# Hybrid transformer block with latent attention, Fourier mixing and layer normalisation

A Trainium2 kernel in Tile, and a series of changes to it. Each change is traced through the code, then its result is given.

The kernel projects 1024 tokens, mixes one branch with a Fourier transform, runs eight-head attention on the other and joins both in a gated output projection with layer normalisation. fp32 operands are split into a high and a low part, and `mm3` adds three matmul products per term. Attention covers 32 pairs of 128-query tiles against 1280 keys in a loop of 34 iterations: iteration n scores pair n+1, finishes the weights of pair n and multiplies pair n-2 by V. Scores lie in five PSUM banks beside three `tr` banks, and the tags `E`, `EH` and `ET` have three slots each. `tc.manual_schedule` keeps all five engines in the order that `SEQ` prints, while the semaphores between engines follow from the tile accesses.

## The inputs

The reference program's inputs, by name, type and shape:

~~~text
x: float32 [1, 1024, 1024]
c: float32 [1, 1024]
ctx: float32 [1, 256, 1024]
c_ctx: float32 [1024]
w_ada: float32 [1, 1024, 3072]
b_ada: float32 [1, 3072]
w_in: float32 [1, 1024, 1952]
b_in: float32 [1, 1952]
q_norm_g: float32 [1, 256]
w_q_up: float32 [1, 256, 768]
kv_norm_g: float32 [1, 128]
w_kv_up: float32 [1, 128, 1024]
w_fourier: float32 [1, 512, 512]
b_fourier: float32 [1, 512]
w_out: float32 [1, 1024, 1024]
b_out: float32 [1, 1024]
post_ln_g: float32 [1, 1024]
post_ln_b: float32 [1, 1024]
~~~

## The kernel

This version passes the check below. Parts that the changes do not touch are left out, as marked.

~~~python
import math
from contextlib import ExitStack
import numpy as np
import concourse.bass as bass
import concourse.tile as tile
from concourse import mybir
from concourse.masks import make_identity
from concourse._compat import with_exitstack
F32 = mybir.dt.float32
F32R = mybir.dt.float32r
F16 = mybir.dt.float16
I32 = mybir.dt.int32
AF = mybir.ActivationFunctionType
ALU = mybir.AluOpType
AX = mybir.AxisListType
ET = mybir.EngineType
PSUM = bass.MemoryType.PSUM
P = 128
D = 1024
T = 1024
TC = 256
HEADS = 8
QK = 96
EPS = 1e-6
ALPHA = 2.0 ** 0.25
SCALE = 1.0 / math.sqrt(QK)
NU4 = int('30')
PVT = '1' == '1'
RP = '0' == '1'
MAN = 'PVAGS'
ON_PE = {(n, 1) for n in range(0, 32, 2)}
KCUT = ((0, 1, 2, 3), (4, 5, 6, 7), (8, 9))
SEQ = "S0a S0b s x1' P0 l0' S0c ga m0 f P1 t0 h1' gv T1a' S1b Ra S1a Rv U1a' S1c T1b' T1c' x0 m1 t1 f U1b' U1c' s l1' ga gv h0".split()
PVL = eval('[[0,1,2,3,4],[5,6,7,8,9]]')
TABP = eval('(("to", 0),)')
HI_CUTS = (((0, 1280, 'a'),), ((0, 1280, 'a'),))
LO_CUTS = (((0, 1280, 'p'),), ((0, 1280, 'p'),))
RBE = 'p'
GME = 'p'
BIA = 'v'
SEQ2 = "S0a S0b s s x1' E P0 l0' S0c ga m0 f P1 E E t0 h1' gv T1a' S1b Ra S1a Rv U1a' S1c T1b' T1c' x0 m1 t1 f U1b' U1c' s s l1' ga gv h0 s s".split()
NSEQ2 = int('30')
NLAST = int('28')
HI_LAST = HI_CUTS
LO_LAST = LO_CUTS
INSIDE = (((4, 18, 20), (5, 22, 23), (6, 26, 26), (7, 28, 29)), ((0, 30, 31), (1, 31, 32)))
NHI = int('8')
EB = int('3')
FT = eval("{'k': [0, 0, 1], 'q': [1, 2], 'r': 4, 'p': [5, 5], 'v': [11, 14, 15, 16, 17], 'g': 18}")
ETB = int('3')
LAG = int('2')
EHB = int('3')
BP = False
BQ = {"0": False, "1": True, "v": "v"}['0']
BV = False
BACC = {'dynamic_dma_scratch_size': int('1024')}
LIFT = 15.0 * math.log(2.0)
@with_exitstack
def tile_hybrid_block(ctx: ExitStack, tc: tile.TileContext, a, out, dbg=None):
    nc = tc.nc
    const = ctx.enter_context(tc.tile_pool(name="const", bufs=1))
    big = ctx.enter_context(tc.tile_pool(name="big", bufs=NU4))
    small = ctx.enter_context(tc.tile_pool(name="small", bufs=2))
    def u4(shape, dt, name):
        return big.tile(shape, dt, tag="u4", name=name)
    def u5(shape, dt, name):
        return pools["e"].tile(shape, dt, tag="E", name=name, bufs=EB)
    pools = {}
    def tr(name):
        return pools["tr"].tile([P, 512], F32, tag="tr", name=name)
    def split(hi, lo, src, eng=None):
        nc.gpsimd.tensor_scalar(out=hi, in0=src, scalar1=1.0, scalar2=0.0, op0=ALU.mult, op1=ALU.add)
        (eng or nc.vector).tensor_tensor(out=lo, in0=src, in1=hi.bitcast(F32), op=ALU.subtract)
    rest = []
    def hi_v(hi, lo, src):
        nc.vector.tensor_scalar(out=hi, in0=src, scalar1=1.0, scalar2=0.0, op0=ALU.mult, op1=ALU.add)
        rest.append((hi, lo, src))
    def lo_v():
        hi, lo, src = rest.pop()
        nc.vector.tensor_tensor(out=lo, in0=src, in1=hi.bitcast(F32), op=ALU.subtract)
    def value(hi):
        return hi.bitcast(F32) if hi.dtype == F32R else hi
    def split_ps(hi, lo, ps, scale=None):
        if scale is None:
            nc.scalar.activation(out=hi, in_=ps, func=AF.Copy)
            nc.vector.tensor_tensor(out=lo, in0=ps, in1=value(hi), op=ALU.subtract)
        else:
# ... lines 88 to 90 left out
    def rsqrt(y, v, n):
        hv = small.tile([P, n], F32, tag="rs_v", name="rs_v")
        t = small.tile([P, n], F32, tag="rs_t", name="rs_t")
# ... lines 94 to 102 left out
    def ln_stats(mv, xt):
        st = small.tile([P, 2, 6], F32, tag="bn", name="bn")
        for i in range(2):
            nc.vector.bn_stats(out=st[:, i, :], in_=xt[:, i * 512:(i + 1) * 512])
        nc.vector.bn_aggr(out=mv, in_=st)
    def dump(name, ap):
        if dbg is not None and name in dbg:
            nc.sync.dma_start(out=dbg[name], in_=ap)
    def mm3(ps, pairs, start=True):
        n = len(pairs)
        for i, (sh, sl, mh, ml) in enumerate(pairs):
            nc.tensor.matmul(ps, lhsT=sh, rhs=mh, start=(start and i == 0), stop=False)
            nc.tensor.matmul(ps, lhsT=sh, rhs=ml, start=False, stop=False)
            nc.tensor.matmul(ps, lhsT=sl, rhs=mh, start=False, stop=(i == n - 1))
    cols = const.tile([P, 51], F32, name="cols")
    nc.sync.dma_start(out=cols, in_=a["cols"])
    cc, bada, bfm, qg, kg, bfo = (cols[:, c0:c1] for c0, c1 in ((0, 16), (16, 32), (32, 44), (44, 46), (46, 47), (47, 51)))
    lift = const.tile([P, 1], F32, name="lift")
    nc.vector.memset(lift, LIFT)
    eps = const.tile([P, 1], F32, name="eps")
    nc.vector.memset(eps, EPS)
    ident = const.tile([P, P], F32, name="ident")
    make_identity(nc, ident)
    sel4 = const.tile([P, 4], F32, name="sel4")
# ... lines 127 to 129 left out
    pools["tr"] = tr_ctx.enter_context(tc.tile_pool(name="ps_tr", bufs=3, space=PSUM, reuse_waits="tile"))
    pools["mm"] = ps_ctx.enter_context(tc.tile_pool(name="ps_mm", bufs=5, space=PSUM, reuse_waits="tile"))
    init = start_ctx.enter_context(tc.tile_pool(name="init", bufs=int("18"), reuse_waits="tile"))
    sc32 = init.tile([P, 8, 32], F32, tag="sc32", name="sc32", bufs=1)
    nc.vector.memset(sc32, 0.0)
    nc.scalar.activation(out=sc32[:, :, 0:2], in_=cc.rearrange("p (k t) -> p k t", t=2), func=AF.Silu)
    def i4(shape, name):
        return init.tile(shape, F32, tag="i4", name=name)
    def mm(name):
        return pools["mm"].tile([P, 512], F32, tag="mm", name=name)
    x_t = [None] * 8
    def load_x(t):
        x_t[t] = i4([P, D], f"x{t}")
        nc.sync.dma_start(out=x_t[t], in_=a["x"][t * P:(t + 1) * P, :])
    w_in = a["w_in"].rearrange("(k p) c -> p k c", p=P)
    class WBlock:
        def __init__(self, col, late=False):
            self.late, self.col, self.hi, self.lo, self.raw = late, col, [None] * 8, [None] * 8, [None] * 2
        def load(self):
            for kh in range(2):
                self.load_half(kh)
        def load_half(self, kh):
            raw = i4([P, 4, 256], f"wr{self.col}_{kh}") if self.late else u4([P, 4, 256], F32, f"wr{self.col}_{kh}")
            nc.sync.dma_start(out=raw, in_=w_in[:, 4 * kh:4 * kh + 4, self.col:self.col + 256])
            self.raw[kh] = raw
        def split(self, kh, act=False, k0=0, k1=4):
            if k0 == 0:
                self.parts = (u4([P, 4, 256], F32R, f"wh{self.col}_{kh}"),
                              u4([P, 4, 256], F32R, f"wl{self.col}_{kh}"))
            hi, lo = self.parts
            (split_ps if act else split)(hi[:, k0:k1], lo[:, k0:k1], self.raw[kh][:, k0:k1])
            for k in range(k0, k1):
                self.hi[4 * kh + k] = hi[:, k, :]
                self.lo[4 * kh + k] = lo[:, k, :]
    class WPack:
        def __init__(self, col):
            self.col, self.raw = col, {}
            self.blocks = [WBlock(col + 256 * b) for b in range(3)]
        def load(self, kh, i):
            raw = self.raw[kh, i] = u4([P, 4, 256], F32, f"wr{kh}{i}")
            for k in range(4):
                b0, b1 = max(0, 4 * i - 3 * k), min(3, 4 * i + 4 - 3 * k)
                if b0 < b1:
                    p0 = 3 * k + b0 - 4 * i
                    nc.sync.dma_start(out=raw[:, p0:p0 + b1 - b0, :].rearrange("p b c -> p (b c)"),
                                      in_=w_in[:, 4 * kh + k, self.col + 256 * b0:self.col + 256 * b1])
        def split(self, kh, i, how=None, p0=0, p1=4):
            if p0 == 0:
                self.parts = (u4([P, 4, 256], F32R, f"wh{kh}{i}"), u4([P, 4, 256], F32R, f"wl{kh}{i}"))
            hi, lo = self.parts
            (how or split)(hi[:, p0:p1], lo[:, p0:p1], self.raw[kh, i][:, p0:p1])
            for p in range(p0, p1):
                k, b = divmod(4 * i + p, 3)
                self.blocks[b].hi[4 * kh + k] = hi[:, p, :]
                self.blocks[b].lo[4 * kh + k] = lo[:, p, :]
    mod = const.tile([P, 8, 4], F32, name="mod")
    w_mod = a["w_ada"].rearrange("(k p) (s c) -> p k s c", p=P, s=3)
    GROUPS = [(i,) for i in range(8)]
# ... lines 188 to 198 left out
    def ada_mms(g):
# ... lines 200 to 206 left out
        row = small.tile([P, 256], F32, tag="h", name="row", bufs=4)
# ... lines 208 to 221 left out
    def norm_factors(tiles, which, mv=None):
        n = len(tiles)
        if mv is None:
            mv = small.tile([P, n, 2], F32, tag="mv", name=f"mv_{which}")
            for i, t in enumerate(tiles):
                ln_stats(mv[:, i, :], t)
        nm = small.tile([P, n], F32, tag="nm", name=f"nm_{which}")
        nc.vector.tensor_scalar_mul(nm, mv[:, :, 0], -1.0)
        rs = small.tile([P, n], F32, tag="rs", name=f"rs_{which}")
        rsqrt(rs, mv[:, :, 1], n)
        return nm, rs
    def layer_norm(tiles, which, engines=("v",)):
        layer_norm_apply(tiles, norm_factors(tiles, which), engines)
    def layer_norm_apply(tiles, factors, engines=("v",), cs=slice(0, D)):
        nm, rs = factors
        for i, t in enumerate(tiles):
            eng = {"v": nc.vector, "g": nc.gpsimd}[engines[i % len(engines)]]
            eng.tensor_scalar(out=t[:, cs], in0=t[:, cs], scalar1=nm[:, i:i + 1], scalar2=rs[:, i:i + 1],
                              op0=ALU.add, op1=ALU.mult)
    def modulate(tiles, dt, which, hi, lo):
# ... lines 242 to 245 left out
        h = small.tile([P, 512], F32, tag="h", name="h", bufs=4)
# ... lines 247 to 250 left out
    GATES = [(8, 1440, 0), (8, 1440 + 256, 1), (0, 416, 0), (0, 416 + 256, 1)]
# ... lines 252 to 254 left out
    def fm_mms(ps, w, m, half, ks, parts=range(3)):
        cs = slice(m * P, (m + 1) * P)
        for k in ks:
            h = hT[k, half]
            for p in parts:
                nc.tensor.matmul(ps, lhsT=(w.hi, w.lo, w.hi)[p][k][:, cs], rhs=h[:, p // 2],
                                 start=(k == 0 and p == 0), stop=(k == 7 and p == 2))
    fps, xps, xnT = {}, {}, {}
    def x_tr(half, dt, ts=range(4)):
        if ts[0] == 0:
            xps[half, dt] = tr(f"x{half}_{dt}")
        pt = xps[half, dt]
        for t in ts:
            nc.tensor.transpose(pt[:, t * P:(t + 1) * P], x_t[4 * half + t][:, dt * P:(dt + 1) * P], ident)
    def x_out(half, dt):
        if (half, dt // 2) not in xnT:
            shape, name = [P, 2, 512], f"xnT{half}{dt // 2}"
            xnT[half, dt // 2] = i4(shape, name) if half else u4(shape, F32, name)
        nc.scalar.activation(out=xnT[half, dt // 2][:, dt % 2], in_=xps[half, dt], func=AF.Copy)
    def xT(half, dt):
        x_tr(half, dt)
        x_out(half, dt)
    def h_tile(half, dt):
        if half == 1 and dt < NHI:
            hh = hT[dt, half] = init.tile([P, 2, 512], F32R, tag="i4", name=f"h{half}{dt}")
# ... lines 280 to 282 left out
        h = small.tile([P, 512], F32, tag="h", name="h", bufs=4)
# ... lines 284 to 286 left out
    def h_first(half, dt):
        hh = hT[dt, half] = u4([P, 2, 512], F32R, f"h{half}{dt}")
        xt, sc, sh = xps[half, dt], mod[:, dt, 2:3], mod[:, dt, 0:1]
        h = small.tile([P, 512], F32, tag="h", name="h", bufs=4)
        nc.scalar.activation(out=hh[:, 0], in_=xt, func=AF.Identity, scale=sc, bias=sh)
        nc.vector.tensor_scalar(out=h, in0=xt, scalar1=sc, scalar2=sh, op0=ALU.mult, op1=ALU.add)
        nc.vector.tensor_tensor(out=hh[:, 1], in0=h, in1=hh[:, 0].bitcast(F32), op=ALU.subtract)
    def fin(half, dt, gs, parts=range(3)):
        for g in gs:
            if dt == 0 and 0 in parts:
                name = f"fin{g}_{half}"
                fps[g, half] = mm(name) if g < 5 else tr(name)
            fm_mms(fps[g, half], wf[g // 2], g % 2, half, (dt,), parts)
# ... lines 300 to 315 left out
    gpart = const.tile([P, 512], F32, name="gpart")
    w_gate = {}
    dram = ctx.enter_context(tc.tile_pool(name="dram", bufs=1, space=bass.MemoryType.DRAM))
    gsum = dram.tile([2, 512], F32, name="gsum")
    def load_gate(ks):
        for k in ks:
            w_gate[k] = i4([P, 1024], f"wgate{k}")
            nc.sync.dma_start(out=w_gate[k], in_=a["w_ada"][k * P:(k + 1) * P, 2048:3072])
# ... lines 324 to 332 left out
    def gate_sums():
        t = small.tile([P, 512], F32, tag="h", name="gsum", bufs=4)
        for r in (0, 64):
            nc.sync.dma_start(out=t[r:r + 1, :], in_=gpart[r + 32:r + 33, :])
        for r in (0, 64):
            nc.vector.tensor_tensor(out=gpart[r:r + 1, :], in0=gpart[r:r + 1, :], in1=t[r:r + 1, :], op=ALU.add)
            nc.sync.dma_start(out=gsum[r // 64:r // 64 + 1, :], in_=gpart[r:r + 1, :])
# ... lines 340 to 350 left out
    def warm_up(n):
        for i in range(n):
            nc.tensor.matmul(warm_ps[:, 0:P], lhsT=ident, rhs=ident, start=True, stop=True)
    warm_ps = mm("warm_up")
    with tc.manual_schedule(engines={ET.PE, ET.SP, ET.DVE, ET.Pool}):
# ... lines 356 to 391 left out
        mv1 = small.tile([P, 4, 2], F32, tag="mv", name="mv_x1")
# ... lines 393 to 438 left out
    def load_wt():
        for k2 in range(4):
            raw = i4([P, 2, 416], f"wtr{k2}")
            nc.sync.dma_start(out=raw, in_=w_in[:, 2 * k2:2 * k2 + 2, 0:416])
            wtr.append(raw)
# ... lines 444 to 472 left out
    ssq = const.tile([P, 8], F32, name="ssq")
    ssk = const.tile([P, 10], F32, name="ssk")
    rq = const.tile([P, 8], F32, name="rq")
    rk = const.tile([P, 10], F32, name="rk")
    rcos = const.tile([P, 8, 32], F32, name="rcos")
    rsin = const.tile([P, 8, 32], F32, name="rsin")
    nc.sync.dma_start(out=rcos, in_=a["rcos"])
    nc.sync.dma_start(out=rsin, in_=a["rsin"])
    def rope(dst, src, cos, sin, n, eng):
        t2 = small.tile([P, n, 32], F32, tag=f"rope{n}", name="rope", bufs=2 if n == 2 else 3)
        eng.tensor_tensor(out=dst, in0=src, in1=cos, op=ALU.mult)
        for hf in range(2):
            o, s = slice(16 * hf, 16 * hf + 16), slice(16 - 16 * hf, 32 - 16 * hf)
            eng.tensor_tensor(out=t2[:, :, o], in0=src[:, :, s], in1=sin[:, :, o], op=ALU.mult)
        nc.gpsimd.tensor_tensor(out=dst, in0=dst, in1=t2, op=ALU.add)
# ... lines 488 to 491 left out
    def token_tile(t):
# ... lines 493 to 502 left out
        sq = small.tile([P, 512], F32, tag="h", name="sq", bufs=4)
        if t < 8:
            nc.scalar.activation(out=sq[:, 0:256], in_=pt_(t)[:, 0:256], func=AF.Square, accum_out=ssq[:, t:t + 1])
        nc.scalar.activation(out=sq[:, 0:128], in_=pt_(t)[:, 256:384], func=AF.Square, accum_out=ssk[:, t:t + 1])
    def normalise(t0, t1):
        ts = slice(t0, t1)
        if t0 < 8:
# ... lines 510 to 562 left out
    dft = const.tile([P, P], F32, name="dft")
# ... lines 564 to 583 left out
    WP = int('1')
# ... lines 585 to 587 left out
    def q_mms(t, hg):
        sl = slice(t * P, (t + 1) * P)
        ps = mm(f"qup{t}{hg}")
        cs = slice(384 * hg, 384 * hg + 384)
        mm3(ps[:, 0:384], [(qT_hi[k][:, sl], qT_lo[k][:, sl], wq[k][0][:, cs], wq[k][1][:, cs])
                           for k in range(2)])
        qps[t, hg] = ps
    def q_out(t, hg):
        ps = qps[t, hg]
        pv = ps[:, 0:384].rearrange("p (h d) -> p h d", d=QK)
        nc.scalar.activation(out=q_sb[hg][:, :, t, 0:64], in_=pv[:, :, 0:64], func=AF.Copy)
        rope(q_sb[hg][:, :, t, 64:96], pv[:, :, 64:96], rcos[:, t, :].unsqueeze(1).to_broadcast([P, 4, 32]),
             rsin[:, t, :].unsqueeze(1).to_broadcast([P, 4, 32]), 4, nc.vector)
    with tc.manual_schedule(engines={ET.PE}):
# ... lines 602 to 612 left out
        pools["e"] = mid_ctx.enter_context(tc.tile_pool(name="epool", bufs=2, reuse_waits="tile"))
        qpool = mid_ctx.enter_context(tc.tile_pool(name="qpool", bufs=2, reuse_waits="tile"))
        q_sb = [qpool.tile([P, 4, 8, QK], F32, tag="q", name=f"q_sb{i}") for i in range(2)]
# ... lines 616 to 642 left out
    split(wk[:, 0, :], wk[:, 1, :], wkr[:, 0, :])
    def ck(i, hl):
        if i < 8:
            return (ck_hi, ck_lo)[hl][:, i * P:(i + 1) * P]
        return ckc[:, hl, (i - 8) * P:(i - 7) * P]
    late = {"on": False, "a": [], "v": []}
    def on_act(f):
        late["a"].append(f) if late["on"] else f()
    def on_dve(f):
        late["v"].append(f) if late["on"] else f()
    def evac(hi, lo, ps, pool, scale=None):
# ... lines 654 to 665 left out
        t = small.tile([P, 512], F32, tag="h", name="sp", bufs=4)
# ... lines 667 to 686 left out
    V = {}
    def build_v(grp, i2, pool):
        if grp == 0 and i2 % 2 == 0:
            V[grp, i2 // 2] = u4([P, 2, 2, 4, 2, 64], F16, f"V{grp}{i2}")
        elif i2 == 0:
            v = qpool.tile([P, 5, 2, 4, 2, 64], F16, tag="q", name="V1")
            for i in range(0, 5, 2):
                V[grp, i // 2] = v[:, i:min(i + 2, 5)]
        pt = tr(f"v{grp}{i2}")
        for i in range(2):
            mm3(pt[:, 256 * i:256 * i + 256],
                [(ck(2 * i2 + i, 0), ck(2 * i2 + i, 1), wv[:, 0, 256 * grp:256 * grp + 256],
                  wv[:, 1, 256 * grp:256 * grp + 256])])
        vt = V[grp, i2 // 2][:, i2 % 2].rearrange("p i h l c -> p (i h) l c")
        evac(vt[:, :, 0, :], vt[:, :, 1, :], pt.rearrange("p (a c) -> p a c", c=64), pool)
    QTs = {}
    def build_qt(h, half, pool):
        pt = tr(f"qh{h}{half}")
        for i in range(4):
            nc.tensor.transpose(pt[0:QK, i * P:(i + 1) * P], q_sb[h // 4][:, h % 4, 4 * half + i, :], ident)
        QT = u4([P, 2, 512], F32R, f"QT{h}{half}")
        evac(QT[0:QK, 0, :], QT[0:QK, 1, :], pt[0:QK, :], pool, -SCALE)
        QTs[h, half] = QT
    NSET = 3
# ... lines 711 to 728 left out
    def key_rope_copy(s):
        for dst, src in ((KTh[s], KTh[0]), (KTl[s], KTl[0]), (KTc[s], KTc[0])):
            nc.sync.dma_start(out=dst[64:96].bitcast(F32), in_=src[64:96].bitcast(F32))
    mixf = gf
    pqs = []
    for par in range(2):
        pq = []
        for nt in range(4):
# ... lines 737 to 742 left out
            else:
                if nt % 2 == 0:
                    t2 = pools["e"].tile([P, 2, 2, 2, 4, 64], F32R, tag="ET", name=f"pqs{par}{nt}", bufs=ETB)
# ... lines 746 to 751 left out
    nyq = pools["e"].tile([72, 2, 258], F32R, tag="EH", name="nyq", bufs=EHB)
    nc.gpsimd.memset(nyq.bitcast(F32), 0.0)
    wn = pools["e"].tile([72, 2, 512], F32R, tag="EH", name="wn", bufs=EHB)
# ... lines 755 to 757 left out
    def first_keys():
        key_rope()
        for c in range(3):
            build_kt(0, c, False)
        build_qt(0, 0, False)
    KR = int("0")
    for par, NK in enumerate((258, 256)):
# ... lines 765 to 771 left out
        if par == 0:
            AT, BT = (u5([P, 2, 2, NK], F32R, f"{ab}T0") for ab in "AB")
        else:
            both = pools["e"].tile([P, 2, 2, 2, NK], F32R, tag="ET", name="ABT1", bufs=ETB)
            AT, BT = both[:, 0], both[:, 1]
        NT_ = nyq[:, par]
# ... lines 778 to 795 left out
        if par == 0:
            wsq = small.tile([P, 512], F32R, tag="h", name="wsq", bufs=4)
            nc.scalar.activation(out=wsq, in_=wkr[:, 1, :], func=AF.Square, scale=kg)
            ones = small.tile([P, P], F32R, tag="h", name="ones", bufs=4)
# ... lines 800 to 803 left out
            vscale = const.tile([P, 2, 4], F32, name="vscale")
            vp = vscale[:, 0]
            nc.scalar.activation(out=vp, in_=vnorm[:, 0:8:2], func=AF.Sqrt)
            nc.vector.tensor_scalar(out=vp, in0=vp, scalar1=1e-18, scalar2=2.0 ** -10, op0=ALU.max, op1=ALU.mult)
            nc.vector.tensor_single_scalar(out=vp.bitcast(I32), in_=vp.bitcast(I32), scalar=0x7F800000, op=ALU.bitwise_and)
            nc.vector.reciprocal(out=vscale[:, 1], in_=vp)
        if par == 1:
            vrow = mm("vrow")
            dg = small.tile([P, 512], F32R, tag="h", name="dg", bufs=4)
# ... lines 813 to 815 left out
            nc.vector.tensor_tensor(out=wkr[:, 1, :], in0=wkr[:, 1, :], in1=vrow, op=ALU.mult)
            split(wv[:, 0, :], wv[:, 1, :], wkr[:, 1, :])
    def fourier_out(par, m, alloc):
        AT, BT, NT_ = four[par]
        NK = (258, 256)[par]
        ms = slice(m * P, (m + 1) * P)
        pa, pb = alloc(f"pa{par}{m}"), alloc(f"pb{par}{m}")
        nc.tensor.matmul(pa[:, 0:NK], lhsT=wn[:, 0, ms], rhs=NT_[:, 0:NK], start=True, stop=False)
        mm3(pa[:, 0:NK], [(wp_hi[:, gp, ms], wp_lo[:, gp, ms], AT[:, gp, 0, :], AT[:, gp, 1, :])
                          for gp in range(2)], False)
        mm3(pb[:, 0:NK], [(wm_hi[:, gp, ms], wm_lo[:, gp, ms], BT[:, gp, 0, :], BT[:, gp, 1, :])
                          for gp in range(2)])
        ta = small.tile([P, 512], F32, tag="h", name="ta", bufs=4)
        nc.scalar.activation(out=ta[:, 0:NK], in_=pa[:, 0:NK], func=AF.Identity, bias=bfo[:, m:m + 1])
        mf = mixf[m]
        if par == 0:
# ... lines 832 to 834 left out
        for ks, r0, r1, op in outs:
            tf = small.tile([P, 512], F32, tag="h", name="tf", bufs=4)
            nc.vector.tensor_tensor(out=tf[:, r0:r1], in0=ta[:, r0:r1], in1=pb[:, r0:r1], op=op)
            nc.gpsimd.tensor_tensor(out=mf[:, ks], in0=tf[:, r0:r1], in1=mf[:, ks], op=ALU.mult)
        return ta
    if KR == 0:
        first_keys()
    for par, NK in enumerate((258, 256)):
        for m in range(4 if par == 0 else 2):
            ta = fourier_out(par, m, mm)
    ps_ctx.close()
    tr_ctx.close()
    at_ctx = ExitStack()
    pools["tr"] = at_ctx.enter_context(tc.tile_pool(name="ps_tr2", bufs=3, space=PSUM, reuse_waits="tile"))
    ps_s = at_ctx.enter_context(tc.tile_pool(name="ps_s", bufs=1, space=PSUM, reuse_waits="tile"))
    SA = ps_s.tile([P, 2560], F32, tag="SS", name="SS")
    class Pair:
        def __init__(self, n):
            self.n, self.h, self.pr = n, n // 4, n % 4
            self.grp, self.e = self.h // 4, self.h % 2
            self.E, self.EH, self.ET = [None, None], [None, None], None
            self.mx = None
            self.po = None
            self.pt = {}
        def q(self, j):
            QT = QTs[self.h, self.pr // 2]
            qs = slice(((2 * self.pr + j) % 4) * P, ((2 * self.pr + j) % 4) * P + P)
            return QT[0:QK, 0, qs], QT[0:QK, 1, qs]
        def s_lat(self, j, c):
            s = self.h % NSET
            if c < 2:
                cs = slice(512 * c, 512 * c + 512)
                k, o = (KTh[s][0:QK, cs], KTl[s][0:QK, cs]), 1536 * j + 512 * c
            else:
                k, o = (KTc[s][0:QK, 0, :], KTc[s][0:QK, 1, :]), 1024 + 256 * j
            mm3(SA[:, o:o + k[0].shape[-1]], [(*self.q(j), *k)])
        def max_lat(self, j):
            if j == 0:
                self.mx = small.tile([P, 4], F32, tag="mx", name="mx")
            self.E[j] = u5([P, 1280], F32, "E")
            nc.vector.tensor_scalar(out=self.E[j], in0=SA[:, 1280 * j:1280 * j + 1280], scalar1=0.0, scalar2=3e38,
                                    op0=ALU.add, op1=ALU.min, accum_out=self.mx[:, 2 + j:3 + j])
        def bias(self, j):
            if BIA == "a":
                nc.scalar.activation(out=self.mx[:, j:j + 1], in_=self.mx[:, 2 + j:3 + j], func=AF.Identity, bias=lift)
            else:
                {"v": nc.vector, "p": nc.gpsimd}[BIA].tensor_scalar(out=self.mx[:, j:j + 1], in0=self.mx[:, 2 + j:3 + j], scalar1=LIFT, scalar2=0.0,
                                    op0=ALU.add, op1=ALU.add)
        def exp(self, j):
            qt = 2 * self.pr + j
            nc.scalar.activation(out=self.E[j], in_=self.E[j], func=AF.Exp, scale=-1.0, bias=self.mx[:, j:j + 1],
                                 accum_out=sums[self.h][:, qt:qt + 1])
        def hi(self, j):
            self.EH[j] = pools["e"].tile([P, 2, 1280], F16, tag="EH", name="EH", bufs=EHB)
            for c0, c1, eng in (HI_LAST if self.n >= NLAST else HI_CUTS)[j]:
                o, i = self.EH[j][:, 0, c0:c1], self.E[j][:, c0:c1]
                if eng == "a":
                    nc.scalar.activation(out=o, in_=i, func=AF.Copy)
                else:
                    {"v": nc.vector, "p": nc.gpsimd}[eng].tensor_scalar(out=o, in0=i, scalar1=1.0, scalar2=0.0,
                                                                        op0=ALU.mult, op1=ALU.add)
        def lo(self, j):
            for c0, c1, eng in (LO_LAST if self.n >= NLAST else LO_CUTS)[j]:
                cs = slice(c0, c1)
                {"v": nc.vector, "p": nc.gpsimd}[eng].tensor_tensor(
                    out=self.EH[j][:, 1, cs], in0=self.E[j][:, cs], in1=self.EH[j][:, 0, cs], op=ALU.subtract)
            self.weights_t()
            nc.sync.dma_start(out=self.ET[:, j], in_=self.EH[j].rearrange("p l k -> p (l k)"), transpose=True)
        def weights_t(self):
            if self.ET is None:
                self.ET = pools["e"].tile([P, 2, 20, P], F16, tag="ET", name="ET", bufs=ETB)
        def on_pe(self, j):
            return (self.n, j) in ON_PE
        def e_tr(self, j, c):
            self.weights_t()
            kts = KCUT[c]
            pt = self.pt[j, c] = tr("et")
            for i, kt in enumerate(kts):
                nc.tensor.transpose(pt[:, i * P:(i + 1) * P], self.E[j][:, kt * P:(kt + 1) * P], ident)
        def e_out(self, j, c, what="av"):
# ... lines 915 to 917 left out
            if "a" in what:
                nc.scalar.activation(out=hi, in_=pt, func=AF.Copy)
            if "v" in what:
                nc.vector.tensor_tensor(out=lo, in0=pt, in1=hi, op=ALU.subtract)
        def pv(self, kts, first=False, last=False):
            if first:
                self.po = tr("pv")
            po = self.po[:, 0:256]
            tiles = self.ET.rearrange("p j t q -> p (j t) q")
            for hl in range(2):
                for kt in kts:
                    v = V[self.grp, kt // 4][:, kt // 2 % 2, kt % 2, self.h % 4]
                    t, d = 10 * hl + kt, 20 + (kt + 2) % 10 - kt
                    e = tiles[:, t:t + d + 1:d, :]
                    if hl == 0:
                        nc.tensor.matmul(po, lhsT=v.rearrange("p l c -> p (l c)"), rhs=e, start=(kt == 0), stop=False)
                    else:
                        g = kt % 2
                        nc.tensor.matmul(po[64 * g:64 * g + 64], lhsT=v[:, 0], rhs=e, start=False,
                                         stop=(kt >= 8), tile_position=(0, 64 * g))
        def pv_top(self):
            mine, other = self.rows()
            self.pvt = small.tile([P, 512], F32, tag="h", name="pvt", bufs=4)
            nc.scalar.activation(out=self.pvt[mine, 0:256], in_=self.po[other, 0:256], func=AF.Copy)
            if RP:
                nc.scalar.activation(out=self.pvt[mine, 256:512], in_=self.po[mine, 0:256], func=AF.Copy)
        def rows(self):
            e = self.e
            return slice(64 * e, 64 * e + 64), slice(64 - 64 * e, 128 - 64 * e)
        def pv_out(self):
            mine, other = self.rows()
            (nc.gpsimd if RP else nc.vector).tensor_tensor(
                out=ats[self.h // 2][mine, 256 * self.pr:256 * self.pr + 256],
                in0=self.pvt[mine, 256:512] if RP else self.po[mine, 0:256], in1=self.pvt[mine, 0:256], op=ALU.add)
    ats, sums, rinv, rbs = {}, {}, {}, {}
    def sum_rows(h):
        rinv[h] = small.tile([P, 8], F32, tag="ri", name="ri", bufs=3)
        nc.vector.reciprocal(out=rinv[h], in_=sums[h])
    def finish_rows(pair, half):
        rb = small.tile([P, 4, 2, 64], F32, tag="h", name="rb", bufs=4)
        for e in range(2):
            o, i = rb[:, :, e, :], rinv[2 * pair + e][:, 4 * half:4 * half + 4].unsqueeze(2).to_broadcast([P, 4, 64])
            if RBE == "a":
                nc.scalar.activation(out=o, in_=i, func=AF.Copy)
            else:
                nc.gpsimd.tensor_scalar(out=o, in0=i, scalar1=1.0, scalar2=0.0, op0=ALU.mult, op1=ALU.add)
        rbs[pair, half] = rb
    def finish_pair(pair, half):
        hs = slice(512 * half, 512 * half + 512)
        rb = rbs[pair, half]
        pt = tr(f"r{pair}{half}")
        for i in range(4):
            nc.tensor.transpose(pt[:, i * P:(i + 1) * P], rb[:, i].rearrange("p a b -> p (a b)"), ident)
        def out():
            nc.vector.scalar_tensor_tensor(out=gm[pair][:, hs], in0=pt, scalar=vscale[:, 0, pair:pair + 1],
                                           in1=gm[pair][:, hs], op0=ALU.mult, op1=ALU.mult)
            {'v': nc.vector, 'p': nc.gpsimd}[GME].tensor_tensor(out=gm[pair][:, hs], in0=ats[pair][:, hs], in1=gm[pair][:, hs], op=ALU.mult)
        on_dve(out)
    ORDER = [4, 5, 6, 7, 0, 1, 2, 3]
    wo, mix, gate = {}, {}, []
    def gate_rows():
        g = u4([P, D], F32, "gate")
        for j in range(2):
            nc.sync.dma_start(out=g[:, 512 * j:512 * j + 512], in_=gsum[j:j + 1, :].to_broadcast([P, 512]))
        gate.append(g)
    raws = {}
    def load_wo(kt, alloc=None):
        raws[kt] = alloc(f"wor{kt}") if alloc else u4([P, D], F32, f"wor{kt}")
        nc.sync.dma_start(out=raws[kt], in_=a["w_out"][kt * P:(kt + 1) * P, :])
    def prep(kt, n=2, part=None, how=None):
        part = part or (lambda name: u4([P, D], F32R, name))
        how = how or split
        src = mixf[kt - 4] if kt >= 4 else gm[kt]
        cs = [slice(D // n * i, D // n * (i + 1)) for i in range(n)]
        def gated(c):
            nc.vector.tensor_tensor(out=raws[kt][:, c], in0=raws[kt][:, c], in1=gate[0][:, c], op=ALU.mult)
        def parts(to, name, c, x):
            if kt not in to:
                to[kt] = (part(f"{name}h{kt}"), part(f"{name}l{kt}"))
            how(to[kt][0][:, c], to[kt][1][:, c], x[:, c])
        return ([lambda c=c: gated(c) for c in cs]
                + [lambda c=c: parts(wo, "wo", c, raws[kt]) for c in cs]
                + [lambda c=c: parts(mix, "m", c, src) for c in cs])
    HALVES = ((0, 512), (512, 1024))
    def out_mms(ps, t, i, cuts=HALVES):
        sl = slice(t * P, (t + 1) * P)
        kt = ORDER[i]
        mh, ml = mix[kt][0][:, sl], mix[kt][1][:, sl]
        wh, wl = wo[kt]
        for st, w in ((mh, wh), (mh, wl), (ml, wh)):
            for c in cuts:
                nc.tensor.matmul(ps[c], lhsT=st, rhs=w[:, c[0]:c[1]], start=(i == 0 and st is mh and w is wh),
                                 stop=(i == 7 and st is ml))
    def po_t(t):
        if t % 4 < 2:
            o = 1536 * (t % 4)
            return {c: SA[:, o + c[0]:o + c[1]] for c in HALVES}
        if t % 4 == 2:
            return {c: tr(f"o{t}{c[0]}") for c in HALVES}
        return {HALVES[0]: SA[:, 1024:1536], HALVES[1]: tr(f"o{t}")}
    NP = 4 * HEADS
    fills = {n: [] for n in range(NP + LAG)}
    fills[0] = [lambda: build_qt(0, 1, False)] + [lambda i2=i2: build_v(0, i2, False) for i2 in range(3, 5)]
    for h in range(HEADS - 1):
        if h % 2:
            for c in range(3):
                fills[4 * h + FT['k'][c]].append(lambda c=c, p=(h + 1) // 2: build_kt(p, c, BP))
        for hf in range(2):
            fills[4 * h + FT['q'][hf]].append(lambda hf=hf, h1=h + 1: build_qt(h1, hf, BQ))
        if h % 2:
            p = h // 2
# ... lines 1029 to 1033 left out
    fills[FT['g']].append(gate_rows)
    pairs = {n: Pair(n) for n in range(NP)}
    def start_head(h):
        if h % 2 == 0:
            ats[h // 2] = u4([P, T], F32, f"at{h}")
        sums[h] = small.tile([P, 8], F32, tag="sums", name="sums")
# ... lines 1040 to 1045 left out
    warm = small.tile([P, 1], F32, tag="warm", name="warm")
    nc.scalar.activation(out=warm, in_=ta[:, 0:1], func=AF.Exp, scale=0.0)
    p0 = pairs[0]
    with tc.manual_schedule(engines={ET.PE}):
        VA, VB = eval('(1,3)')
        for i2 in range(VA):
            build_v(0, i2, False)
        p0.s_lat(0, 0)
        p0.s_lat(0, 1)
        p0.s_lat(0, 2)
        for i2 in range(VA, VB):
            build_v(0, i2, False)
        if "m0'" not in SEQ:
            p0.max_lat(0)
        if "t0'" not in SEQ:
            p0.bias(0)
        if "x0'" not in SEQ:
            p0.exp(0)
        if "h0'" not in SEQ and not p0.on_pe(0):
            p0.hi(0)
        if "l0'" not in SEQ and not p0.on_pe(0):
            p0.lo(0)
        p0.s_lat(1, 0)
        p0.s_lat(1, 1)
        p0.s_lat(1, 2)
        for i2 in range(VB, 3):
            build_v(0, i2, False)
        if "m1'" not in SEQ:
            p0.max_lat(1)
        if "t1'" not in SEQ:
            p0.bias(1)
        if "x1'" not in SEQ:
            p0.exp(1)
        if "h1'" not in SEQ:
            p0.hi(1)
        if "l1'" not in SEQ:
            p0.lo(1)
        for m in range(2, 4):
            fourier_out(1, m, tr)
    for m in range(4):
        dump(f"mixf{m}", mixf[m])
    with tc.manual_schedule(engines={{'P': ET.PE, 'V': ET.DVE, 'A': ET.Activation, 'G': ET.Pool, 'S': ET.SP}[c] for c in MAN}):
        for n in range(NP + LAG):
            nxt, prv = pairs.get(n + 1), pairs.get(n - LAG)
            h = n // 4
            if nxt is not None and (n + 1) % 4 == 0:
                start_head((n + 1) // 4)
            fill = fills[n]
            for kt, r, _ in INSIDE[0] + INSIDE[1]:
                if n == r:
                    load_wo(kt)
            for kt, _, r in INSIDE[0] + INSIDE[1]:
                if n == r:
                    steps += prep(kt, how=split_ps if n >= NP - 2 else None)
            for op in (SEQ2 if n >= NSEQ2 else SEQ):
                k = int(op[1]) if len(op) > 1 and op[1].isdigit() else 0
                who, c = nxt, op[0]
                if op[-1] == "'":
                    who = pairs.get(n)
                if c in "PR":
                    who = prv
                if c in "SCmtxhlPRTU" and who is None:
                    continue
                if c in "hlTU" and who.on_pe(k) != (c in "TU"):
                    continue
                if c == "S":
                    for hf in range(3):
                        if len(op) == 2 or op[2] == "abc"[hf]:
                            who.s_lat(k, hf)
                elif c == "m":
                    who.max_lat(k)
                elif c == "t":
                    who.bias(k)
                elif c == "x":
                    who.exp(k)
                elif op == "ga" or op == "gv":
                    for ab in ("a" if op == "ga" else "av"):
                        for f in late[ab]:
                            f()
                        late[ab].clear()
                elif c == "T":
                    who.e_tr(k, "abc".index(op[2]))
                elif c == "U":
                    who.e_out(k, "abc".index(op[2]))
                elif c == "h":
                    who.hi(k)
                elif c == "l":
                    who.lo(k)
                elif c == "P":
                    lst = PVL[int(op[1])]
                    who.pv(lst, first=lst[0] == 0, last=lst[-1] == 9)
                elif c == "R":
                    who.pv_out() if op == "Rv" else who.pv_top()
                elif c == "f":
                    if fill:
                        late["on"] = n > 0
                        fill.pop(0)()
                        late["on"] = False
                elif c == "s":
                    if steps:
                        steps.pop(0)()
                elif c == "E":
                    if n >= NP - 1 and early:
                        t, i = early.pop(0)
                        done.add((t, i))
                        if t not in pss:
                            pss[t] = po_t(t)
                        out_mms(pss[t], t, i)
            while fill:
                fill.pop(0)()
            for ab in "av":
                for f in late[ab]:
                    f()
                late[ab].clear()
            if n % 4 == 3 and n < NP - 1:
                sum_rows(n // 4)
            if n == NP + LAG - 1:
# ... lines 1163 to 1172 left out
    tail = ctx.enter_context(tc.tile_pool(name="tail", bufs=8, reuse_waits="tile"))
    def tl(name):
        return tail.tile([P, D], F32, tag="tl", name=name)
    def tw(name):
        return tail.tile([P, D], F32R, tag="tw", name=name)
# ... lines 1178 to 1188 left out
    def finish(t, ps):
        sl = slice(t * P, (t + 1) * P)
        xr = tl(f"xr{t}")
        nc.sync.dma_start(out=xr, in_=a["x"][sl, :])
        nc.vector.scalar_tensor_tensor(out=xr, in0=xr, scalar=ALPHA, in1=bo, op0=ALU.mult, op1=ALU.add)
        st = small.tile([P, 3, 6], F32, tag="bnf", name="bnf")
        for j, c in enumerate(ps):
            cs = slice(*c)
            nc.vector.tensor_tensor(out=xr[:, cs], in0=ps[c], in1=xr[:, cs], op=ALU.add)
            nc.vector.bn_stats(out=st[:, j, :], in_=xr[:, cs])
        mv = small.tile([P, 2], F32, tag="mvf", name="mvf")
        nc.vector.bn_aggr(out=mv, in_=st[:, 0:len(ps), :])
        rs = small.tile([P, 1], F32, tag="rsf", name="rsf")
        if t == 7:
            nm = small.tile([P, 1], F32, tag="nmf", name="nmf")
            nc.vector.tensor_scalar(out=nm, in0=mv[:, 0:1], scalar1=-1.0, scalar2=0.0, op0=ALU.mult, op1=ALU.add)
        rsqrt(rs, mv[:, 1:2], 1)
        for c in ps:
            cs = slice(*c)
            if t == 7 and c[0] >= 512:
                nc.scalar.activation(out=xr[:, cs], in_=xr[:, cs], func=AF.Identity, bias=nm)
                nc.gpsimd.tensor_tensor(out=xr[:, cs], in0=xr[:, cs], in1=lng[:, cs], op=ALU.mult)
                continue
            nc.vector.scalar_tensor_tensor(out=xr[:, cs], in0=xr[:, cs], scalar=mv[:, 0:1], in1=lng[:, cs],
                                           op0=ALU.subtract, op1=ALU.mult)
        for c in ps:
            cs = slice(*c)
            nc.vector.scalar_tensor_tensor(out=xr[:, cs], in0=xr[:, cs], scalar=rs, in1=lnb[:, cs],
                                           op0=ALU.mult, op1=ALU.add)
            nc.sync.dma_start(out=out[sl, cs], in_=xr[:, cs])
    for t in range(3):
        if t not in pss:
            pss[t] = po_t(t)
    for i in range(8):
        for t in range(3):
            if (t, i) not in done:
                out_mms(pss[t], t, i)
    for t in range(3):
        finish(t, pss[t])
    for t in range(3, 7):
        ps = po_t(t)
        for i in range(8):
            out_mms(ps, t, i)
        finish(t, ps)
    ps = dict(zip(((0, 512), (512, 768), (768, 1024)),
                  (tr("o70"), SA[:, 1024:1280], SA[:, 0:256])))
    for c in ps:
        for i in range(8):
            out_mms(ps, 7, i, (c,))
    finish(7, ps)
    at_ctx.close()
def _constants():
    n = np.arange(512, dtype=np.float64)
    s = 1.0 / math.sqrt(1024 * 128)
    c = np.arange(128)[:, None]
    j = np.arange(64)[None, :]
    ct = np.cos(2 * np.pi * ((c * j) % 128) / 128) * s
    ct[:, 0] *= 0.5
# ... lines 1247 to 1249 left out
    def tab(k):
        ang = 2 * np.pi * ((n[:, None] * k[None, :]) % 1024) / 1024
        t = np.stack([np.cos(ang), np.sin(ang)])
        return np.ascontiguousarray(t.reshape(2, 4, 128, -1).transpose(0, 2, 1, 3)).astype(np.float32)
    to = tab(2.0 * np.arange(256) + 1)
    te = tab(2.0 * np.arange(258))
    inv = (np.float32(10000.0) ** (-np.arange(0, 16, 2, dtype=np.float32) / np.float32(16))).astype(np.float32)
    tok = np.arange(1024)
    ang = np.concatenate([(tok // 64).astype(np.float32)[:, None] * inv,
                          (tok % 64).astype(np.float32)[:, None] * inv], 1).astype(np.float32)
    cs = np.cos(ang.astype(np.float64))
    sn = np.sin(ang.astype(np.float64))
    lay = lambda t: np.ascontiguousarray(t.reshape(8, 128, 32).transpose(1, 0, 2)).astype(np.float32)
    return {"dft": dft, "to": to, "te": te, "rcos": lay(np.concatenate([cs, cs], 1)),
            "rsin": lay(np.concatenate([-sn, sn], 1))}
def _layout(inputs):
# ... lines 1266 to 1286 left out
def kernel(**inputs):
# ... lines 1288 to 1292 left out
    for name, v in arrays.items():
        feed[f"in_{name}_dram"] = v
        aps[name] = nc.dram_tensor(f"in_{name}_dram", v.shape, mybir.dt.from_np(v.dtype), kind="ExternalInput").ap()
    out = nc.dram_tensor("out_0_dram", (1024, 1024), F32, kind="ExternalOutput").ap()
# ... lines 1297 to 1301 left out
~~~

## The check

Each version is built for the chip and then run in the instruction-level simulator with its race detector on. The run must end, and the outputs must be finite and agree with the reference within bounds. A version can fail by a data race (a PSUM bank conflict among them), a semaphore race, a deadlock, NaN or inf, wrong values, a read of memory that it has not written, or a refusal by the build. The simulator fills memory that was never written with NaN and refuses most reads of bytes that still belong to an earlier tile. Tile gives a tile its slot at its first write; tiles of one tag take their slots in the order in which the code first writes them, while other ready work may be reordered; a deadlock over slots is found when the kernel is built.

## Change 1, to the kernel above

~~~diff
--- before.py
+++ after.py
@@ -28,17 +28,16 @@
 PVT = '1' == '1'
 RP = '0' == '1'
 MAN = 'PVAGS'
-ON_PE = {(n, 1) for n in range(0, 32, 2)}
+ON_PE = set()
 KCUT = ((0, 1, 2, 3), (4, 5, 6, 7), (8, 9))
-SEQ = "S0a S0b s x1' P0 l0' S0c ga m0 f P1 t0 h1' gv T1a' S1b Ra S1a Rv U1a' S1c T1b' T1c' x0 m1 t1 f U1b' U1c' s l1' ga gv h0".split()
+SEQ = "h0' s S0b f ga S0a P0 S1a P1 S1c S0c m0 l0' gv S1b c0 x1' h1' t0 Ra m1 Rv x0 c1 t1 s l1' f ga gv".split()
 PVL = eval('[[0,1,2,3,4],[5,6,7,8,9]]')
 TABP = eval('(("to", 0),)')
 HI_CUTS = (((0, 1280, 'a'),), ((0, 1280, 'a'),))
 LO_CUTS = (((0, 1280, 'p'),), ((0, 1280, 'p'),))
 RBE = 'p'
 GME = 'p'
-BIA = 'v'
-SEQ2 = "S0a S0b s s x1' E P0 l0' S0c ga m0 f P1 E E t0 h1' gv T1a' S1b Ra S1a Rv U1a' S1c T1b' T1c' x0 m1 t1 f U1b' U1c' s s l1' ga gv h0 s s".split()
+SEQ2 = "h0' s s S0b f ga S0a E P0 S1a P1 E E S1c S0c m0 l0' gv S1b c0 x1' h1' t0 Ra m1 Rv x0 c1 t1 s s l1' f ga gv s s".split()
 NSEQ2 = int('30')
 NLAST = int('28')
 HI_LAST = HI_CUTS
@@ -847,7 +846,8 @@
     at_ctx = ExitStack()
     pools["tr"] = at_ctx.enter_context(tc.tile_pool(name="ps_tr2", bufs=3, space=PSUM, reuse_waits="tile"))
     ps_s = at_ctx.enter_context(tc.tile_pool(name="ps_s", bufs=1, space=PSUM, reuse_waits="tile"))
-    SA = ps_s.tile([P, 2560], F32, tag="SS", name="SS")
+    SL = [ps_s.tile([P, 1024], F32, tag=f"SL{j}", name=f"SL{j}") for j in range(2)]
+    SC = ps_s.tile([P, 512], F32, tag="SC", name="SC")
     class Pair:
         def __init__(self, n):
             self.n, self.h, self.pr = n, n // 4, n % 4
@@ -864,22 +864,23 @@
             s = self.h % NSET
             if c < 2:
                 cs = slice(512 * c, 512 * c + 512)
-                k, o = (KTh[s][0:QK, cs], KTl[s][0:QK, cs]), 1536 * j + 512 * c
+                k, to = (KTh[s][0:QK, cs], KTl[s][0:QK, cs]), SL[j][:, cs]
             else:
-                k, o = (KTc[s][0:QK, 0, :], KTc[s][0:QK, 1, :]), 1024 + 256 * j
-            mm3(SA[:, o:o + k[0].shape[-1]], [(*self.q(j), *k)])
+                k, to = (KTc[s][0:QK, 0, :], KTc[s][0:QK, 1, :]), SC[:, 256 * j:256 * j + 256]
+            mm3(to, [(*self.q(j), *k)])
+        def minimum(self, j, src, dst, c):
+            nc.vector.tensor_scalar(out=dst, in0=src, scalar1=0.0, scalar2=3e38, op0=ALU.add, op1=ALU.min,
+                                    accum_out=self.mx[:, c:c + 1])
         def max_lat(self, j):
             if j == 0:
-                self.mx = small.tile([P, 4], F32, tag="mx", name="mx")
+                self.mx = small.tile([P, 6], F32, tag="mx", name="mx")
             self.E[j] = u5([P, 1280], F32, "E")
-            nc.vector.tensor_scalar(out=self.E[j], in0=SA[:, 1280 * j:1280 * j + 1280], scalar1=0.0, scalar2=3e38,
-                                    op0=ALU.add, op1=ALU.min, accum_out=self.mx[:, 2 + j:3 + j])
+            self.minimum(j, SL[j], self.E[j][:, 0:1024], 2 + j)
+        def max_ctx(self, j):
+            self.minimum(j, SC[:, 256 * j:256 * j + 256], self.E[j][:, 1024:1280], 4 + j)
         def bias(self, j):
-            if BIA == "a":
-                nc.scalar.activation(out=self.mx[:, j:j + 1], in_=self.mx[:, 2 + j:3 + j], func=AF.Identity, bias=lift)
-            else:
-                {"v": nc.vector, "p": nc.gpsimd}[BIA].tensor_scalar(out=self.mx[:, j:j + 1], in0=self.mx[:, 2 + j:3 + j], scalar1=LIFT, scalar2=0.0,
-                                    op0=ALU.add, op1=ALU.add)
+            nc.vector.tensor_scalar(out=self.mx[:, j:j + 1], in0=self.mx[:, 2 + j:3 + j], scalar1=self.mx[:, 4 + j:5 + j],
+                                    scalar2=LIFT, op0=ALU.min, op1=ALU.add)
         def exp(self, j):
             qt = 2 * self.pr + j
             nc.scalar.activation(out=self.E[j], in_=self.E[j], func=AF.Exp, scale=-1.0, bias=self.mx[:, j:j + 1],
@@ -927,7 +928,7 @@
             for hl in range(2):
                 for kt in kts:
                     v = V[self.grp, kt // 4][:, kt // 2 % 2, kt % 2, self.h % 4]
-                    t, d = 10 * hl + kt, 20 + (kt + 2) % 10 - kt
+                    t, d = 10 * hl + kt, 20
                     e = tiles[:, t:t + d + 1:d, :]
                     if hl == 0:
                         nc.tensor.matmul(po, lhsT=v.rearrange("p l c -> p (l c)"), rhs=e, start=(kt == 0), stop=False)
@@ -1010,11 +1011,10 @@
                                  stop=(i == 7 and st is ml))
     def po_t(t):
         if t % 4 < 2:
-            o = 1536 * (t % 4)
-            return {c: SA[:, o + c[0]:o + c[1]] for c in HALVES}
+            return {c: SL[t % 4][:, c[0]:c[1]] for c in HALVES}
         if t % 4 == 2:
             return {c: tr(f"o{t}{c[0]}") for c in HALVES}
-        return {HALVES[0]: SA[:, 1024:1536], HALVES[1]: tr(f"o{t}")}
+        return {HALVES[0]: SC, HALVES[1]: tr(f"o{t}")}
     NP = 4 * HEADS
     fills = {n: [] for n in range(NP + LAG)}
     fills[0] = [lambda: build_qt(0, 1, False)] + [lambda i2=i2: build_v(0, i2, False) for i2 in range(3, 5)]
@@ -1057,6 +1057,8 @@
             build_v(0, i2, False)
         if "m0'" not in SEQ:
             p0.max_lat(0)
+        if "c0'" not in SEQ:
+            p0.max_ctx(0)
         if "t0'" not in SEQ:
             p0.bias(0)
         if "x0'" not in SEQ:
@@ -1072,6 +1074,8 @@
             build_v(0, i2, False)
         if "m1'" not in SEQ:
             p0.max_lat(1)
+        if "c1'" not in SEQ:
+            p0.max_ctx(1)
         if "t1'" not in SEQ:
             p0.bias(1)
         if "x1'" not in SEQ:
@@ -1104,7 +1108,7 @@
                     who = pairs.get(n)
                 if c in "PR":
                     who = prv
-                if c in "SCmtxhlPRTU" and who is None:
+                if c in "SmctxhlPRTU" and who is None:
                     continue
                 if c in "hlTU" and who.on_pe(k) != (c in "TU"):
                     continue
@@ -1114,6 +1118,8 @@
                             who.s_lat(k, hf)
                 elif c == "m":
                     who.max_lat(k)
+                elif c == "c":
+                    who.max_ctx(k)
                 elif c == "t":
                     who.bias(k)
                 elif c == "x":
@@ -1231,7 +1237,7 @@
             out_mms(ps, t, i)
         finish(t, ps)
     ps = dict(zip(((0, 512), (512, 768), (768, 1024)),
-                  (tr("o70"), SA[:, 1024:1280], SA[:, 0:256])))
+                  (tr("o70"), SC[:, 0:256], SL[0][:, 0:256])))
     for c in ps:
         for i in range(8):
             out_mms(ps, 7, i, (c,))
~~~

The change splits `SA` into `SL[0]`, `SL[1]` and `SC`, adds `max_ctx` beside `max_lat`, empties `ON_PE`, gives `pv` a fixed stride of 20 and reorders `SEQ` and `SEQ2`. Two things are to be checked: whether `max_lat` and `max_ctx` both fill `E[j]` and `mx` before `bias` and `exp` read them, and whether each `E` slot is released by `lo` before `m0` or `m1` needs it.

`max_lat(j)` writes `E[j][:, 0:1024]` and column `2 + j` of `mx`; `max_ctx(j)` writes `E[j][:, 1024:1280]` and column `4 + j`. `bias(j)` reads both columns and writes column `j`, which `exp(j)` reads with all of `E[j]`. For pair n+1 `SEQ` and `SEQ2` print `m0`, `c0`, `t0`, `x0` and `m1`, `c1`, `t1` in these orders, and `x1'` follows one iteration later. Pair 0 gets both `max_ctx` calls before the loop, because neither `c0'` nor `c1'` is in `SEQ`. Both parts are complete before each read. Each `j` now has latent keys before context keys, so the stride of 20 in `pv` picks the same key tile twice.

Tag `E` has `EB` = 3 slots, written in the order (n,0), (n,1), (n+1,0), (n+1,1). `m0` takes the slot of (n-1,1), last read by `l1'` one iteration earlier. `m1` takes that of (n,0), last read by `l0'`, which stands before `m1`. Both waits point back in an order that all five engines keep, so neither closes a circle.

Verdict: it passes the check.

Result: the version passed the check.

## Change 2, to the kernel above

~~~diff
--- before.py
+++ after.py
@@ -28,9 +28,9 @@
 PVT = '1' == '1'
 RP = '0' == '1'
 MAN = 'PVAGS'
-ON_PE = {(n, 1) for n in range(0, 32, 2)}
+ON_PE = set()
 KCUT = ((0, 1, 2, 3), (4, 5, 6, 7), (8, 9))
-SEQ = "S0a S0b s x1' P0 l0' S0c ga m0 f P1 t0 h1' gv T1a' S1b Ra S1a Rv U1a' S1c T1b' T1c' x0 m1 t1 f U1b' U1c' s l1' ga gv h0".split()
+SEQ = "gv S0a S0c S0b x1' f m0 ga h1' P0 S1b P1 S1a S1c t0 x0 Ra gv m1 f l1' t1 Rv h0 l0 ga s s".split()
 PVL = eval('[[0,1,2,3,4],[5,6,7,8,9]]')
 TABP = eval('(("to", 0),)')
 HI_CUTS = (((0, 1280, 'a'),), ((0, 1280, 'a'),))
@@ -38,7 +38,7 @@
 RBE = 'p'
 GME = 'p'
 BIA = 'v'
-SEQ2 = "S0a S0b s s x1' E P0 l0' S0c ga m0 f P1 E E t0 h1' gv T1a' S1b Ra S1a Rv U1a' S1c T1b' T1c' x0 m1 t1 f U1b' U1c' s s l1' ga gv h0 s s".split()
+SEQ2 = "gv S0a S0c S0b x1' f m0 ga h1' E P0 S1b P1 E E S1a S1c t0 x0 Ra gv m1 f l1' t1 s Rv h0 l0 ga s s s".split()
 NSEQ2 = int('30')
 NLAST = int('28')
 HI_LAST = HI_CUTS
@@ -1055,15 +1055,12 @@
         p0.s_lat(0, 2)
         for i2 in range(VA, VB):
             build_v(0, i2, False)
-        if "m0'" not in SEQ:
-            p0.max_lat(0)
-        if "t0'" not in SEQ:
-            p0.bias(0)
-        if "x0'" not in SEQ:
-            p0.exp(0)
-        if "h0'" not in SEQ and not p0.on_pe(0):
+        p0.max_lat(0)
+        p0.bias(0)
+        p0.exp(0)
+        if "h0'" not in SEQ:
             p0.hi(0)
-        if "l0'" not in SEQ and not p0.on_pe(0):
+        if "l0'" not in SEQ:
             p0.lo(0)
         p0.s_lat(1, 0)
         p0.s_lat(1, 1)
~~~

The change empties `ON_PE`, reorders `SEQ` and `SEQ2` so that `h0` and `l0` serve the next pair within the same iteration, and makes the first pair's opening steps unconditional. Two things are to be checked: whether the `ET` slot that `l0` takes has had its last `pv` read earlier in program order, and whether `hi` and `lo` run exactly once for every pair and `j`.

Tag `ET` has `ETB` = 3 slots. In iteration n `l0` calls `weights_t` for pair n+1, whose `ET` is still `None`, while pairs n and n-1 hold two slots. The third belonged, from n = 2 on, to pair n-2, which is `prv` because `LAG` is 2. `P0` and `P1` are its last readers, and both stand before `l0` in `SEQ` and in `SEQ2`. For this slot the transposing DMA waits for matmuls that come earlier, and these need nothing from `l0`, so the slot comes free.

For `j = 0`, neither `h0'` nor `l0'` is in `SEQ`, so `p0.hi(0)` and `p0.lo(0)` run before the loop, after `p0.exp(0)`. `h0` and `l0` then serve pairs 1 to 31 at n = 0 to 30; later `nxt` is `None` and they are skipped. For `j = 1`, `h1'` and `l1'` serve pairs 0 to 31 at n = 0 to 31, each after its single `x1'`. `ON_PE` is empty, so the `on_pe` filter drops none. Every half of `ET` is written once before `pv` reads it.

Verdict: it passes the check.

Result: the version passed the check.

## Change 3, on top of change 1

~~~diff
--- before.py
+++ after.py
@@ -28,9 +28,9 @@
 PVT = '1' == '1'
 RP = '0' == '1'
 MAN = 'PVAGS'
-ON_PE = set()
+ON_PE = {(n, 1) for n in range(0, 32, 2)}
 KCUT = ((0, 1, 2, 3), (4, 5, 6, 7), (8, 9))
-SEQ = "h0' s S0b f ga S0a P0 S1a P1 S1c S0c m0 l0' gv S1b c0 x1' h1' t0 Ra m1 Rv x0 c1 t1 s l1' f ga gv".split()
+SEQ = "S0a S0b s x1' P0 l0' S0c ga m0 f P1 t0 h1' gv T1a' S1b Ra S1a Rv U1a' S1c T1b' T1c' x0 m1 t1 f U1b' U1c' s l1' ga gv h0".split()
 PVL = eval('[[0,1,2,3,4],[5,6,7,8,9]]')
 TABP = eval('(("to", 0),)')
 HI_CUTS = (((0, 1280, 'a'),), ((0, 1280, 'a'),))
~~~

The change puts the even pairs' `j = 1` back into `ON_PE` and replaces `SEQ` with the earlier order that has `T` and `U` steps, leaving `SEQ2` as it is. Two things are to be checked: whether `max_ctx` runs for every pair before `bias` and `exp` read `mx` and `E`, and whether pair 30 has both halves of `ET` written across the switch at `NSEQ2`.

For pair n+1 the new `SEQ` holds `m0`, `t0`, `x0`, `m1` and `t1`, but neither `c0` nor `c1`, the only loop steps that call `max_ctx`. Pair 0 is served before the loop, since `c0'` and `c1'` are absent from `SEQ`. At n = 0 `m0` makes a new six-column `mx` for pair 1 and writes column 2 alone. `t0` then runs `bias(0)`, whose `scalar1=self.mx[:, 4 + j:5 + j]` reads column 4 of that tile, and nothing has written it. The first place breaks at this read of `mx`. A chip would take stale bytes as the context minimum, and `exp` would go on to the unwritten columns 1024 to 1279 of `E[0]`.

`ON_PE` holds (30, 1), and n = 30 uses `SEQ2`. There the `on_pe` filter skips `h1'` and `l1'` of pair 30, while `SEQ2` has no `T` or `U` step. `self.ET[:, 1]` of pair 30 stays unwritten, and `P0` reads it at n = 32. This is a second fault; the `mx` read at n = 0 is met first.

Verdict: it reads memory that it has not written, or goes out of bounds.

Result: the version read memory that it had not written, or went out of bounds.

~~~text
RuntimeError: Attempt to read data for sbuf tensor mx_2820 (id: 346) accessed memory that's uninitialized
~~~

## Change 4, on top of change 2

This one passes the check and is taken as given; a later change starts from it.

~~~diff
--- before.py
+++ after.py
@@ -1055,9 +1055,12 @@
         p0.s_lat(0, 2)
         for i2 in range(VA, VB):
             build_v(0, i2, False)
-        p0.max_lat(0)
-        p0.bias(0)
-        p0.exp(0)
+        if "m0'" not in SEQ:
+            p0.max_lat(0)
+        if "t0'" not in SEQ:
+            p0.bias(0)
+        if "x0'" not in SEQ:
+            p0.exp(0)
         if "h0'" not in SEQ:
             p0.hi(0)
         if "l0'" not in SEQ:
~~~

## Change 5, on top of change 4

~~~diff
--- before.py
+++ after.py
@@ -1090,6 +1090,8 @@
             h = n // 4
             if nxt is not None and (n + 1) % 4 == 0:
                 start_head((n + 1) // 4)
+            if n % 4 == 3 and n < NP - 1:
+                sum_rows(n // 4)
             fill = fills[n]
             for kt, r, _ in INSIDE[0] + INSIDE[1]:
                 if n == r:
~~~

The change adds a call of `sum_rows(n // 4)` near the start of each iteration with `n % 4 == 3` and `n < NP - 1`, before the `SEQ` steps, and keeps the call at the end. Two things are to be checked: whether all eight columns of `sums[h]` are written before each `reciprocal` reads them, and whether the three `ri` slots hold every `rinv` tile until `finish_rows` has read it.

`exp` writes column `2 * self.pr + j` of `sums[h]`, so the eight columns of head 0 come from pairs 0 to 3. Pair 3 writes column 6 by `x0` at n = 2 and column 7 by `x1'` among the `SEQ` steps of n = 3. The added `sum_rows(n // 4)` is emitted at n = 3 before those steps. Its `nc.vector.reciprocal(out=rinv[h], in_=sums[h])` reads all eight columns of `sums[0]`. As the read comes first in the code, the later write of column 7 is ordered behind it. Seven columns are written and one is not, so the first place breaks here.

Each of heads 0 to 6 now makes two `ri` tiles in these calls, and `rinv[h]` keeps the second. Heads 0 and 1 make four tiles in three slots; the fourth takes the slot of head 0's early tile, and the two kept in `rinv` hold theirs. That early tile has no reader: `finish_rows` for pair 0 also needs `rinv[1]`, absent at n = 3, and `rinv[0]` is replaced in the same iteration. This read would therefore not harm a chip; it breaks the simulator's rule on unwritten memory.

Verdict: it reads memory that it has not written, or goes out of bounds.

Result: the version read memory that it had not written, or went out of bounds.

~~~text
RuntimeError: Attempt to read data for sbuf tensor sums_2686 (id: 331) accessed memory that's partially uninitialized
~~~

## Change 6, to the kernel above

~~~diff
--- before.py
+++ after.py
@@ -28,9 +28,9 @@
 PVT = '1' == '1'
 RP = '0' == '1'
 MAN = 'PVAGS'
-ON_PE = {(n, 1) for n in range(0, 32, 2)}
+ON_PE = set()
 KCUT = ((0, 1, 2, 3), (4, 5, 6, 7), (8, 9))
-SEQ = "S0a S0b s x1' P0 l0' S0c ga m0 f P1 t0 h1' gv T1a' S1b Ra S1a Rv U1a' S1c T1b' T1c' x0 m1 t1 f U1b' U1c' s l1' ga gv h0".split()
+SEQ = "S0b h0' S0a s s x1' S0c l0' f ga h1' S1c l1' P0 m0 P1 ga Ra t0 gv f S1b S1a Rv m1 gv t1 x0".split()
 PVL = eval('[[0,1,2,3,4],[5,6,7,8,9]]')
 TABP = eval('(("to", 0),)')
 HI_CUTS = (((0, 1280, 'a'),), ((0, 1280, 'a'),))
@@ -38,7 +38,7 @@
 RBE = 'p'
 GME = 'p'
 BIA = 'v'
-SEQ2 = "S0a S0b s s x1' E P0 l0' S0c ga m0 f P1 E E t0 h1' gv T1a' S1b Ra S1a Rv U1a' S1c T1b' T1c' x0 m1 t1 f U1b' U1c' s s l1' ga gv h0 s s".split()
+SEQ2 = "S0b h0' S0a s s s s x1' S0c l0' f ga h1' S1c l1' E P0 m0 P1 E E ga Ra t0 gv f S1b S1a Rv m1 gv t1 x0 s s".split()
 NSEQ2 = int('30')
 NLAST = int('28')
 HI_LAST = HI_CUTS
~~~

The change empties `ON_PE` and reorders `SEQ` and `SEQ2`, moving `h0` to the pair's own iteration and `S1c` ahead of `m0`. Two things are to be checked: whether `S1c`, writing the `SA` bank that also holds `S0c`'s columns, leaves those values intact for `max_lat(0)`, and whether the `E`, `EH` and `tr` slots each step needs are released by steps that precede it on every engine.

`S0c` writes `SA` columns 1024 to 1279 and `S1c` columns 1280 to 1535, which together are one bank of 512 fp32 values. The three matmuls of `S0c` end their group before `S1c` begins, in TensorE order. The Trainium skill's page "PSUM — Partial Sum Buffer" states that the first matmul of a group clears the written-bits of its bank and not the data. `S1c` names no column below 1280, and nothing adds to `S0c`'s columns before `m0`. `max_lat(0)` reads intact values.

`l0'` and `l1'` both stand before `m0`, so both `E` tiles of pair n have had their last read when `m0` and `m1` need slots. In `EH`, also three slots, `h0'` takes that of (n-2,1) and `h1'` that of (n-1,0), whose DMAs belong to earlier iterations. In `tr`, what a fill defers through `late` is flushed by `gv` before the second `f`, and the `pv` tile is last read by `Rv`. In `ET`, `l0'` takes the slot of pair n-3, last read by `P1` one iteration earlier. Each of these waits points back in the code, and all five engines keep that order, so they form no circle.

Verdict: it passes the check.

Result: the version passed the check.
